# A change to a kernel

A Trainium2 kernel in Tile for eight cores. Each change is traced through the code before it is run; then its result is given, and at the end why.

## The inputs

From the reference program:

~~~python
D_MODEL = 1024
BATCH = 1
SEQ = 512
DEPTH = 2
CHUNK = 64
N_HEADS_M = 4
DH_M = 256
W_M = N_HEADS_M * DH_M
CONV_W = 4
N_HEADS_A = 8
DH_A = 128
W_A = N_HEADS_A * DH_A
N_HEADS_IDX = 8
DH_IDX = 64
IDX_W_SCALE = (N_HEADS_IDX ** -0.5) * (DH_IDX ** -0.5)
TOPK_MAX = 256
Q_BLOCK = 128
D_FF = 2816
ROPE_THETA = 10000.0
EPS = 1e-6
NEG = -1e30
FORGET_BIAS_LO = 3.0
FORGET_BIAS_HI = 6.0
SPLITS = (W_M, W_M, W_M, W_M, N_HEADS_M, N_HEADS_M, W_A, DH_A, DH_A,
          N_HEADS_IDX * DH_IDX, N_HEADS_IDX, DH_IDX, D_MODEL, D_MODEL)
N_IN = sum(SPLITS)
OFF_F = 4 * W_M + N_HEADS_M
kernel_name = 'hybrid_mlstm_dsa_sandwich_block'
_drawn_inputs = setup_float32
def setup_float32(seed: int = 0) -> dict:
    key = jax.random.key(0)
    ks = jax.random.split(key, 16)
    def nrm(k, shape, scale):
        return jax.random.normal(k, shape, jnp.float32) * scale
    def gain(k, shape):
        return 1.0 + 0.05 * jax.random.normal(k, shape, jnp.float32)
    b_in = nrm(ks[6], (DEPTH, N_IN), 0.02)
    b_in = b_in.at[:, OFF_F:OFF_F + N_HEADS_M].add(
        jnp.linspace(FORGET_BIAS_LO, FORGET_BIAS_HI, N_HEADS_M, dtype=jnp.float32))
    return {
        'x': nrm(ks[0], (BATCH, SEQ, D_MODEL), 1.0),
        'norm_mix_pre': gain(ks[1], (DEPTH, D_MODEL)),
        'norm_mix_post': gain(ks[2], (DEPTH, D_MODEL)),
        'norm_ffn_pre': gain(ks[3], (DEPTH, D_MODEL)),
        'norm_ffn_post': gain(ks[4], (DEPTH, D_MODEL)),
        'w_in': nrm(ks[5], (DEPTH, D_MODEL, N_IN), D_MODEL ** -0.5),
        'b_in': b_in,
        'conv_qk': nrm(ks[7], (DEPTH, CONV_W, 2 * W_M), CONV_W ** -0.5),
        'norm_mlstm_head': gain(ks[8], (DEPTH, W_M)),
        'norm_idx_k': gain(ks[9], (DEPTH, DH_IDX)),
        'w_branch_mlstm': nrm(ks[10], (DEPTH, W_M, D_MODEL), W_M ** -0.5),
        'w_branch_attn': nrm(ks[11], (DEPTH, W_A, D_MODEL), W_A ** -0.5),
        'w_out': nrm(ks[12], (DEPTH, D_MODEL, D_MODEL), D_MODEL ** -0.5),
        'w_ffn_gate': nrm(ks[13], (DEPTH, D_MODEL, D_FF), D_MODEL ** -0.5),
        'w_ffn_up': nrm(ks[14], (DEPTH, D_MODEL, D_FF), D_MODEL ** -0.5),
        'w_ffn_down': nrm(ks[15], (DEPTH, D_FF, D_MODEL), D_FF ** -0.5),
    }
def setup_float32(seed=0):
    import zlib
    import numpy as np
    out = dict(_drawn_inputs(seed))
    spreads = {}
    factors = {}
    for name, (base, spread) in spreads.items():
        noise = np.random.default_rng([zlib.crc32(name.encode()), seed]).standard_normal(out[name].shape)
        drawn = base * np.exp(spread * noise) if base else spread * noise
        out[name] = __import__('jax').numpy.asarray(drawn.astype(out[name].dtype))
    for name, factor in factors.items():
        out[name] = (out[name] * factor).astype(out[name].dtype)
    return out
def setup_inputs():
    return {k: jnp.asarray(v).astype(jnp.bfloat16) for k, v in setup_float32(0).items()}
~~~

## The kernel

This version passes the check below. Parts that the changes do not touch are left out, as marked.

~~~python
import contextlib
import math
import numpy as np
import ml_dtypes
import concourse.bass as bass
from concourse import mybir
from concourse.replica_groups import get_cc_xor_peer_info
BF = mybir.dt.bfloat16
F32 = mybir.dt.float32
ALU = mybir.AluOpType
ACTF = mybir.ActivationFunctionType
AX = mybir.AxisListType
G8 = [list(range(8))]
S = 512
DEPTH = 2
EPS = 1e-6
NEG = -1e30
OFF_MQ, OFF_MK, OFF_MV, OFF_MO = 0, 1024, 2048, 3072
OFF_IF = 4096
OFF_AQ = 4104
OFF_AK = 5128
OFF_GM = 5968
KVW = 840
IDX_W_SCALE = (8 ** -0.5) * (64 ** -0.5)
C8 = ("core_a", "core_b", "hbm")
CH = [q * 2 + j for j in range(2) for q in range(4)]
def input_shard_spec():
    return {
        "x": (None, C8, None),
        "w_ffn_gate": (None, None, C8),
        "w_ffn_up": (None, None, C8),
        "w_ffn_down": (None, C8, None),
    }
def _rope_table(dim):
    half = dim // 2
    inv = 10000.0 ** (-np.arange(half, dtype=np.float32) / np.float32(half))
    ang = np.arange(S, dtype=np.float32)[:, None] * inv[None, :].astype(np.float32)
    c, s = np.cos(ang).astype(np.float32), np.sin(ang).astype(np.float32)
    return np.concatenate([c, c], 1), np.concatenate([-s, s], 1)
def kernel(tc, ins, outs):
# ... lines 41 to 51 left out
        np.roll(eye, 64, axis=0),
# ... lines 53 to 62 left out
    NB = bf_np.shape[1]
# ... lines 64 to 67 left out
        for kh in range(2):
# ... lines 69 to 82 left out
    ):
        def psum(name, shape=(128, 512)):
            return pp.tile(list(shape), F32, name=name, tag="acc")
        def psum_t(shape, dt, name):
            return pt.tile(shape, dt, name=name, tag="tr")
        def f32w(name, shape=(128, 512)):
            return tp.tile(list(shape), F32, name=name, tag="f32w", bufs=5)
        tiles_of, dgs_of = {}, {}
        def small(name, shape, dt=F32, bufs=2):
            tiles_of[name] = t_ = tp.tile(list(shape), dt, name=name, tag=name, bufs=bufs)
            return t_
        def act_set(name):
            tc.keep_in_program_order(nc.scalar.preload_act_table_set(name))
        def warm(n, w=384):
            for _ in range(n):
                tc.keep_in_program_order(nc.tensor.matmul(idle[:, 0:w], lhsT=EYE, rhs=bc[:, 0:w], start=True, stop=True))
        EXP_SET = "exp_and_others"
        class InOrder:
            def __init__(self, eng):
                self.eng, self.last = eng, None
            def __getattr__(self, name):
                def issue(*a, **k):
                    with contextlib.ExitStack() as st:
                        if self.last is not None:
                            st.enter_context(tc.issue_after(self.last))
                        r = getattr(self.eng, name)(*a, **k)
                    self.last = r.ins
                    return r
                return issue
        pool, stream = InOrder(nc.gpsimd), InOrder(nc.sync)
        MANUAL = {mybir.EngineType.PE, mybir.EngineType.Activation, mybir.EngineType.DVE}
        LN_SET, RSQ_SET, SILU_SET = "natural_log_exp_and_others", "abs_reciprocal_sqrt_and_small", "silu_and_others"
        def exchange(dst, src, pattern, gather, stream):
            with tc.collective(replica_groups=G8, shared_outs=[dst], sems=1, stream=stream) as cc:
                (recv,) = cc.sems
                kw = dict(repeat=pattern) if gather else dict(rearrange=pattern)
                cc.remote_dma_broadcast_einops(dst, src, remote_sem=recv, **kw)
                cc.wait_inc(recv, 16, acquire=[dst])
        def pair_exchange(dst, src, stream):
            with tc.collective(replica_groups=G8, shared_outs=[dst], sems=1, stream=stream) as cc:
                (recv,) = cc.sems
                for arm in tc.SwitchCoreId([mybir.EngineType.Pool], n=128):
                    peer = get_cc_xor_peer_info(arm.logical, 1, node_id_4=arm.node_id_4)
                    cc.remote_dma(dst, src, remote_sem=recv, pid=peer.peer_pid, routing_id=peer.peer_routing_id, dma_engine_mask=peer.peer_dma_mask)
                cc.wait_inc(recv, 16, acquire=[dst])
        def load(dst, src):
            stream.dma_start(out=dst, in_=src)
        def load_cols(dst, src, step):
            for k in range(0, dst.shape[1], step):
                load(dst[:, k:k + step, :], src[:, k:k + step, :])
        x_in = tp.tile([64, 1024], BF, name="x_in", tag="f32w", bufs=5)
        load(x_in[:], ins["x"][0])
        bc = cp.tile([128, NB], BF, name="bc")
        blk = lambda i: bc[:, i * 128:(i + 1) * 128]
        EYE, ONES1024, ONES, ONES256, HEYE = (blk(i) for i in range(5))
        SEL = [blk(5), blk(6)]
        ROLL = blk(7)
        CAT, SAT = bc[:, 1024:1536], bc[:, 1536:2048]
        nc.scalar.dma_start(out=bc[:, 0:384], in_=bf_d[:, 0:384])
        idle = pw.tile([128, 512], F32, name="idle", tag="idle")
        grow = cp.tile([48, 128], BF, name="grow")
        rope = cp.tile([128, 384], F32, name="rope")
        CI, SI, CA, SA = rope[:, 0:64], rope[:, 64:128], rope[:, 128:256], rope[:, 256:384]
        nik_all = cp.tile([64, DEPTH, 64], BF, name="nik_all")
# ... lines 147 to 150 left out
        brow = cp.tile([1, DEPTH, KVW + 8], BF, name="brow")
        nc.scalar.dma_start(out=grow[0:16, :], in_=ins["norm_mix_pre"][:, :].rearrange("l (c p) -> (l c) p", p=128))
        fc = cp.tile([128, 576], F32, name="fc")
        gpost = cp.tile([128, DEPTH, 256], BF, name="gpost")
        TOKQ = fc[:, 448:576]
        EYEF, SELQ, TRIM, SWAP = fc[:, 0:128], fc[:, 128:192], fc[:, 192:320], fc[:, 320:448]
        NORMS = ("norm_mix_pre", "norm_ffn_pre", "norm_ffn_post")
        def indexer_weights(l):
            wl = ins["w_in"][l].rearrange("(k p) c -> p k c", p=128)
            w_kv = wp.tile([128, 8, KVW + 8], BF, name="w_kv")
            load_cols(w_kv[:, :, 256:KVW], wl[:, :, OFF_AK + 256:OFF_AK + KVW], 1)
            load(w_kv[:, :, KVW:KVW + 8], wl[:, :, OFF_IF:OFF_IF + 8])
            return w_kv
# ... lines 164 to 167 left out
        sel = cp.tile([4, 129], F32, name="sel")
        adm = cp.tile([128, 256], F32, name="adm")
        selb = cp.tile([4, 128], BF, name="selb")
        selc = cp.tile([36, 1], BF, name="selc")
        rowB = cp.tile([36, 512], BF, name="rowB")
        kcs = cp.tile([64, DEPTH, 128], F32, name="kcs")
        NP = 30
        prow = cp.tile([32, 128], BF, name="prow")
        pcol = cp.tile([128, NP], F32, name="pcol")
        gcol = cp.tile([128, 48], F32, name="gcol")
        PR = {}
        epsc = cp.tile([128, 1], F32, name="epsc")
        nc.vector.memset(epsc[:], EPS)
        l16 = cp.tile([128, 1], F32, name="l16")
        nc.vector.memset(l16[:], math.log(16.0))
        leps = cp.tile([128, 1], F32, name="leps")
        nc.vector.memset(leps[:], math.log(EPS / 2))
        ones4 = cp.tile([4, 1], F32, name="ones4")
        nc.vector.memset(ones4[:], 1.0)
        def key_tables(l_, eng):
            n_ = nik_all[:, l_, :]
            eng.tensor_tensor(out=kcs[:, l_, 0:64], in0=CI[0:64], in1=n_, op=ALU.mult)
            eng.tensor_tensor(out=kcs[:, l_, 64:96], in0=SI[0:64, 0:32], in1=n_[:, 32:64], op=ALU.mult)
            eng.tensor_tensor(out=kcs[:, l_, 96:128], in0=SI[0:64, 32:64], in1=n_[:, 0:32], op=ALU.mult)
        pid = nc.sync.partition_id()
        def more_constants():
            load(fc[:, 0:192], f32_d[:, 0:192])
            load(rope[0:64, 128:384], rope_d[bass.ds(pid * 64, 64), 128:384])
        def late_constants(part):
            if part == 0:
                load(sel[:], sel_d[bass.ds(pid, 1), :, :].rearrange("o a b -> (o a) b"))
                for h in range(2):
                    load(adm[h * 64:(h + 1) * 64, :], adm_d[bass.ds(pid, 1), h, :].broadcast_to([64, 256]))
                return
            if part == 1:
                load(bc[:, 896:NB], bf_d[:, 896:NB])
                return
            load(nmh[:], ins["norm_mlstm_head"][:, bass.ds(pid * 128, 128)].rearrange("l p -> p l"))
            load(bc[:, 384:896], bf_d[:, 384:896])
            load(fc[:, 192:576], f32_d[:, 192:576])
        def late_rows():
            return [(gpost[q * 32:(q + 1) * 32], ins["norm_mix_post"][:, q * 256:(q + 1) * 256].unsqueeze(0).broadcast_to([32, DEPTH, 256])) for q in range(4)] + [
                (grow[i * 16:(i + 1) * 16, :], ins[NORMS[i]][:, :].rearrange("l (c p) -> (l c) p", p=128)) for i in range(1, 3)]
        def interleave(small_, big):
            for i in range(max(len(small_), len(big))):
                for part in (small_, big):
                    if i < len(part):
                        load(*part[i])
# ... lines 216 to 233 left out
        def param_cols():
            ppr = psum_t([128, NP], BF, "ppr")
            nc.tensor.transpose(ppr[:], prow[0:NP, :], EYE[0:NP, 0:NP])
            nc.scalar.copy(out=pcol[:], in_=ppr[:])
        nmh = cp.tile([128, DEPTH], BF, name="nmh")
        gcol0 = cp.tile([128, 16], F32, name="gcol0")
        def gain_cols(dst, n, copy=nc.vector.tensor_copy):
            pg_ = psum_t([128, n], BF, "pgc")
            nc.tensor.transpose(pg_[:], grow[0:n, :], EYE[0:n, 0:n])
            copy(out=dst[:].rearrange("p (n j q) -> p n j q", j=2, q=4), in_=pg_[:].rearrange("p (n q j) -> p n j q", j=2, q=4))
        def gain(i, l):
            r = i * 16 + l * 8
            src = gcol0 if i == 0 else gcol
            return src[:, r:r + 8].unsqueeze(2).broadcast_to([128, 8, 32])
        def col(*key):
            return pcol[:, PR[key]:PR[key] + 1]
        xT = [ap.tile([128, 8, 32], F32, name=f"xT{hf}") for hf in range(2)]
# ... lines 251 to 253 left out
        for hf in range(2):
# ... lines 255 to 257 left out
        def square(src, hf):
            sq = small(f"sq{hf}", [128, 8, 32], BF, 1)
            nc.scalar.activation(out=sq[:], in_=src, func=ACTF.Square)
            return sq
        def inv_rms(sq, hf):
            pr = psum_t([128, 32], F32, "pr")
            for kk in range(8):
                nc.tensor.matmul(pr[:], lhsT=ONES1024, rhs=sq[:, kk, :], start=kk == 0, stop=kk == 7)
            rs = small(f"rs{hf}", [128, 32], F32, 1)
            nc.scalar.activation(out=rs[:], in_=pr[:], func=ACTF.Abs_reciprocal_sqrt, bias=epsc[:])
            return rs[:].unsqueeze(1).broadcast_to([128, 8, 32])
        def norm_in(zT, hf, g_post):
            sq = square(zT, hf)
            zg = small(f"zg{hf}", [128, 8, 32], F32, 1)
            nc.vector.tensor_tensor(out=zg[:], in0=zT, in1=g_post, op=ALU.mult)
            return zg, sq
        def norm_add(zg, sq, hf, dst):
            rs = inv_rms(sq, hf)
            nc.vector.tensor_tensor(out=zg[:], in0=zg[:], in1=rs, op=ALU.mult)
            nc.vector.tensor_tensor(out=dst, in0=xT[hf][:], in1=zg[:], op=ALU.add)
        def rope_apply(dst, src, Ct, St, n, d, P0, P1, name, eng=nc.vector):
            h = d // 2
            a = tp.tile([128, n, d], F32, name=f"ra{name}", tag=f"ra{n}_{d}")
            b = tp.tile([128, n, d], F32, name=f"rb{name}", tag=f"rb{n}_{d}")
            P = P1 - P0
            cb = Ct[P0:P1].unsqueeze(1).broadcast_to([P, n, d])
            eng.tensor_tensor(out=a[P0:P1], in0=src, in1=cb, op=ALU.mult)
            s1 = St[P0:P1, 0:h].unsqueeze(1).broadcast_to([P, n, h])
            s2 = St[P0:P1, h:d].unsqueeze(1).broadcast_to([P, n, h])
            eng.tensor_tensor(out=b[P0:P1, :, 0:h], in0=src[:, :, h:d], in1=s1, op=ALU.mult)
            eng.tensor_tensor(out=b[P0:P1, :, h:d], in0=src[:, :, 0:h], in1=s2, op=ALU.mult)
            eng.tensor_tensor(out=dst, in0=a[P0:P1], in1=b[P0:P1], op=ALU.add)
        hT = ap.tile([128, 8, 64], BF, name="hT")
        hTlo = ap.tile([128, 8, 64], BF, name="hTlo")
        def layer_pre(l, hf, h_all, zT_fn=None, g_post=None):
            hp_ = ap.tile([128, 8, 32], BF, name=f"hp{hf}")
# ... lines 294 to 314 left out
        def gathered(name):
            return ap.tile([128, 2, 8, 8, 32], BF, name=name, tag="h_all")
        def squares():
            return [wp.tile([128, 8, 1024], BF, name=n_) for n_ in ("w_bm", "w_ba", "w_o")]
# ... lines 319 to 321 left out
        for hf in (0, 1, 0, 1):
            next(pre[hf], None)
        for l in range(DEPTH):
# ... lines 325 to 331 left out
            w_m = w_m1 if l else wp.tile([128, 8, 512], BF, name="w_m", tag="w_m")
            def load_m(i, o):
                load_cols(w_m[:, :, i * 128:(i + 1) * 128], wl[:, :, bass.ds(o + pid * 128, 128)], 2)
# ... lines 335 to 337 left out
            w_ag = w_ag1 if l else wp.tile([128, 8, 384], BF, name="w_ag", tag="w_ag")
            w_aq, w_g = w_ag[:, :, 0:128], w_ag[:, :, 128:384]
            def load_square(w_, src, k0=0, k1=8, l=l):
                for k in range(k0, k1):
                    for c in range(2):
                        load(w_[:, k, c * 512:(c + 1) * 512], src[l, k * 128:(k + 1) * 128, c * 512:(c + 1) * 512])
            def load_late():
                if l == 0:
                    late_constants(1)
                load_m(2, OFF_MV)
                if l == 0:
                    late_constants(2)
                load_m(3, OFF_MO)
                for i in range(2):
                    load_cols(w_g[:, :, i * 128:(i + 1) * 128], wl[:, :, bass.ds(OFF_GM + i * 1024 + pid * 128, 128)], 2)
            def load_ffn():
                w_f2 = wp.tile([128, 8, 704], BF, name="w_f2", tag="w_m")
                w_fg, w_fu = w_f2[:, :, 0:352], w_f2[:, :, 352:704]
                load_cols(w_fg, ins["w_ffn_gate"][l].rearrange("(k p) c -> p k c", p=128), 1)
                load_cols(w_fu, ins["w_ffn_up"][l].rearrange("(k p) c -> p k c", p=128), 1)
                w_fd = wp.tile([128, 3, 1024], BF, name="w_fd", tag="w_ag")
                for kt in range(3):
                    r = 128 if kt < 2 else 96
                    for c in range(2):
                        load(w_fd[:r, kt, c * 512:(c + 1) * 512], ins["w_ffn_down"][l, kt * 128:kt * 128 + r, c * 512:(c + 1) * 512])
                return w_f2, w_fd
            def own_mm(dst, w, c0, c1, n, idx=False):
                srcs = [hT] + ([hTlo] if (hp and idx) else [])
                for si, src in enumerate(srcs):
                    for kk in range(8):
                        for g, c in enumerate((c0, c1)):
                            nc.tensor.matmul(dst[g * 64:(g + 1) * 64], lhsT=src[:, kk, :], rhs=w[:, CH[kk], c:c + n], start=si == 0 and kk == 0, stop=False)
                for g, c in enumerate((c0, c1)):
                    nc.tensor.matmul(dst[g * 64:(g + 1) * 64], lhsT=ones_row[:, 0:64], rhs=brow[0:1, l, c:c + n], start=False, stop=True)
            def proj(name, w, c0, ps_=None, k0=0, k1=8):
                ps_ = ps_ or psum(name)
                for kk in range(k0, k1):
                    nc.tensor.matmul(ps_[:], lhsT=w[:, CH[kk], c0:c0 + 128], rhs=h_all[:, :, :, kk, :], start=kk == 0, stop=kk == 7)
                return ps_[:].rearrange("p (h r t) -> p h r t", h=2, t=32)
            def proj_part(ps_, w, c0, hf, k0=0, k1=8):
                for kk in range(k0, k1):
                    nc.tensor.matmul(ps_[:, hf * 256:(hf + 1) * 256], lhsT=w[:, CH[kk], c0:c0 + 128], rhs=h_all[:, hf, :, kk, :], start=kk == 0, stop=kk == 7)
            def tokens(ps_):
                return ps_[:].rearrange("p (h r t) -> p h r t", h=2, t=32)
            def nat(t_):
                return t_.rearrange("p (r h t) -> p h r t", h=2, t=32)
            qkT = ap.tile([128, 2, 2, 512], BF, name="qkT", tag="qkT")
            pres = {}
            def conv_weights(l_, i):
                dg = small(f"dg{i}", [128, 4, 128], BF, 1)
                for j in range(4):
                    c_ = col(("cq", "ck")[i], l_, j)
                    if l_ == 0:
                        nc.scalar.activation(out=dg[:, j, :], in_=EYE, func=ACTF.Copy, scale=c_)
                    else:
                        pool.tensor_scalar_mul(out=dg[:, j, :], in0=EYE, scalar1=c_)
                dgs_of[l_, i] = dg
            def qk_evac(i, pq):
                pre = small("pre", [128, 516], BF)
                nc.gpsimd.memset(pre[:, 0:4], 0.0)
                nc.scalar.activation(out=nat(pre[:, 4:516]), in_=pq, func=ACTF.Identity, bias=col(("mq", "mk")[i], l, 0))
                pres[i] = pre
            def qk_conv(i):
                dg, pre = dgs_of[l, i], pres[i]
                pc = psum("pc")
                for j in range(4):
                    nc.tensor.matmul(pc[:], lhsT=dg[:, j, :], rhs=pre[:, 1 + j:513 + j], start=j == 0, stop=j == 3)
                nc.scalar.activation(out=qkT[:, 0, i, :], in_=pc[:], func=ACTF.Silu)
# ... lines 406 to 432 left out
            ki4 = tp.tile([64, 4, 64], BF, name="ki4")
# ... lines 434 to 445 left out
            NK = 2 if hp else 1
# ... lines 447 to 449 left out
            kip = tp.tile([128, 2, 64], BF, name="kip")
            nc.scalar.copy(out=kip[:, 0:NK], in_=ptk[:, 0:NK])
            kv_all = ap.tile([128, 4, 8, 64], BF, name="kv_all", tag="kv_all")
# ... lines 453 to 468 left out
            if hp:
                qir = tp.tile([128, 4, 64], F32, name="qir", tag="qir")
                rope_apply(qir[:], piq[:, 0:256].rearrange("p (n d) -> p n d", n=4), CI, SI, 4, 64, 0, 128, "qi")
                qi2 = tp.tile([128, 4, 2, 64], BF, name="qi2")
                nc.vector.tensor_copy(out=qi2[:, :, 0, :], in_=qir[:])
                nc.vector.tensor_tensor(out=qi2[:, :, 1, :], in0=qir[:], in1=qi2[:, :, 0, :], op=ALU.subtract)
            else:
                qi2 = tp.tile([128, 2, 2, 64], BF, name="qi2")
# ... lines 477 to 480 left out
            wsel = tp.tile([128, 4, 64], F32 if hp else BF, name="wsel")
# ... lines 482 to 488 left out
            if_all = ap.tile([4, 2, 8, 64], F32, name="if_all", tag="if_all")
            exchange(if_all[:], ifp[:], "R p j t -> S p j R t", True, "if")
            NQ = qi2.shape[1]
            def key_value():
                pkv = psum("pkv")
                own_mm(pkv[:, 0:128], w_kv, 0, 128, 128)
                return pkv
            def key_rope(pkv):
                kf = tp.tile([64, 128], F32, name="kf", tag="qir")
                nc.scalar.copy(out=kf[:], in_=pkv[0:64, 0:128])
                kv_tok = tp.tile([128, 128], BF, name="kv_tok")
                nc.scalar.copy(out=kv_tok[64:128, :], in_=pkv[64:128, 0:128])
                rope_apply(kv_tok[0:64, :].unsqueeze(1), kf[:].unsqueeze(1), CA, SA, 1, 128, 0, 64, "k", pool)
                return kv_tok
            qiT = tp.tile([128, 4, 128], BF, name="qiT")
# ... lines 504 to 514 left out
            def half_biases():
                pool.tensor_scalar_mul(out=bo2[:, 4:5], in0=col("aq", l, 0), scalar1=128 ** -0.5)
                pool.tensor_scalar_mul(out=bo2[:, 0:1], in0=col("mo", l, 0), scalar1=0.5)
                pool.tensor_scalar_mul(out=bo2[:, 2:3], in0=col("gm", l, 0), scalar1=0.5)
                pool.tensor_scalar_mul(out=bo2[:, 3:4], in0=col("ga", l, 0), scalar1=0.5)
# ... lines 520 to 523 left out
            rowA = ap.tile([4, 2, 512], F32, name="rowA", tag="zp0")
            rowM = ap.tile([4, 512], F32, name="rowM", tag="Mb")
            rowC = ap.tile([4, 2, 512], BF, name="rowC")
# ... lines 527 to 530 left out
            def decay_rows():
                pool.tensor_tensor(out=rowC[:, 0, :], in0=rowM[:], in1=rowA[:, 0, :], op=ALU.subtract)
                pool.tensor_tensor(out=rowA[:, 1, :], in0=ir, in1=rowA[:, 0, :], op=ALU.subtract)
                pool.tensor_copy(out=rowB[0:4, :], in_=rowA[:, 1, :])
                pool.tensor_tensor(out=rowB[32:36, :], in0=rowA[:, 1, :], in1=rowB[0:4, :], op=ALU.subtract)
            def floor_rows():
                pool.tensor_tensor(out=rowA[:, 1, :], in0=rowA[:, 0, :], in1=rowC[:, 0, :], op=ALU.add)
# ... lines 538 to 541 left out
            def head_sum(j):
                for kh in range(2):
                    nc.tensor.matmul(psS[kh * 64:(kh + 1) * 64, 0:256], lhsT=wsel[:, j, :], rhs=rls[j][:, kh * 256:(kh + 1) * 256], start=j == 0, stop=j == 3)
            for j in range(4):
# ... lines 546 to 555 left out
                rl = f32w("rl") if hp else tp.tile([128, 512], BF, name="rl", tag="f32w", bufs=5)
# ... lines 557 to 569 left out
            sc = ap.tile([128, 256], F32, name="sc")
            nc.vector.tensor_tensor(out=sc[:], in0=psS[:, 0:256], in1=adm[:], op=ALU.add)
            wk = ap.tile([128, 256], F32, name="wk")
            top = ap.tile([128, 128], F32, name="top")
# ... lines 574 to 599 left out
            kvp = tp.tile([128, 2, 64], BF, name="kvp")
# ... lines 601 to 608 left out
            Mb = ap.tile([128, 512], F32, name="Mb", tag="Mb")
            nc.scalar.activation(out=Mb[:], in_=pM[:], func=ACTF.Identity, bias=l16[:])
            Md = ap.tile([128, 4, 128], F32, name="Md", tag="Md")
# ... lines 612 to 617 left out
            aqb = tp.tile([128, 512], BF, name="aqb", tag="aqb")
# ... lines 619 to 622 left out
            acol = small("acol", [128, 4])
            nc.scalar.copy(out=acol[:], in_=pa[:])
            nc.scalar.activation(out=rowC[:, 1, :], in_=rowA[:, 1, :], func=ACTF.Exp, scale=-2.0, bias=leps[0:4])
            prl = psum("prl")
            nc.tensor.matmul(prl[:], lhsT=ROLL, rhs=aqb[:], start=True, stop=True)
            aq1 = tp.tile([128, 512], BF, name="aq1", tag="aq1")
            pool.tensor_tensor(out=aq1[:], in0=aqb[:], in1=CAT, op=ALU.mult)
            aq2 = tp.tile([128, 512], BF, name="aq2")
            nc.scalar.copy(out=aq2[:], in_=prl[:])
            pool.tensor_tensor(out=aq2[:], in0=aq2[:], in1=SAT, op=ALU.mult)
            qa = ap.tile([128, 8, 64], BF, name="qa")
            pool.tensor_tensor(out=qa[:].rearrange("p s t -> p (s t)"), in0=aq1[:], in1=aq2[:], op=ALU.add)
            q_all = ap.tile([128, 8, 64], BF, name="q_all")
            exchange(q_all[:], qa[:], "R p S t -> S p R t", False, "q")
            pvf = proj("pvf", w_m, 256)
            sTs, dws = {}, {}
            def ml_decay(st):
                W = 512 - st * 128
                dw = f32w("dw")
                nc.scalar.activation(out=dw[:, 0:128], in_=Md[:, st, :], func=ACTF.Exp, scale=-1.0, bias=acol[:, st:st + 1])
                if W > 128:
                    nc.scalar.activation(out=dw[:, 128:W], in_=Mb[:, st * 128 + 128:512], func=ACTF.Exp, scale=-1.0, bias=acol[:, st:st + 1])
                dws[st] = dw
            def ml_score(st):
                W = 512 - st * 128
                pS = psum("pS")
                for d in range(2):
                    nc.tensor.matmul(pS[:, 0:W], lhsT=qkT[:, d, 1, st * 128:(st + 1) * 128], rhs=qkT[:, d, 0, st * 128:512], start=d == 0, stop=d == 1)
                sb = small("sb", [128, 512], BF)
                nc.scalar.copy(out=sb[:, 0:W], in_=pS[:, 0:W])
                sT = small("sT", [128, 512], BF, 4)
                pool.tensor_tensor(out=sT[:, 0:W], in0=sb[:, 0:W], in1=dws[st][:, 0:W], op=ALU.mult)
                sTs[st] = sT
            acc = {}
            def ml_sum(st):
                W = 512 - st * 128
                if st == 0:
                    acc["n"], acc["d"] = psum("pn"), idle
                sT = sTs[st]
                nc.tensor.matmul(acc["n"][:, st * 128:512], lhsT=vt[:, st, :], rhs=sT[:, 0:W], start=st == 0, stop=st == 3)
                nc.tensor.matmul(acc["d"][:, st * 128:512], lhsT=ONES, rhs=sT[:, 0:W], start=st == 0, stop=st == 3)
            vA = ap.tile([128, 4, 128], BF, name="vA")
            def attn_v():
                pva = psum_t([128, 4, 128], BF, "pva")
                for j in range(4):
                    nc.tensor.transpose(pva[:, j, :], kv_all[:, 1, 2 * j:2 * j + 2, :], EYE)
                return pva
            def den_floor():
                pem = psum("pem")
                nc.tensor.matmul(pem[:], lhsT=selb[:], rhs=rowC[:, 1, :], start=True, stop=True)
                return pem
            gps = {}
            def gate_mm(i, w_, c0, k0, k1):
                if k0 == 0:
                    gps[i] = psum("pg")
                for kk in range(k0, k1):
                    nc.tensor.matmul(gps[i][:], lhsT=w_[:, CH[kk], c0:c0 + 128], rhs=h_all[:, :, :, kk, :], start=kk == 0, stop=kk == 7)
            def gate_src(i):
                return gps[i][:].rearrange("p (h r t) -> p h r t", h=2, t=32)
            gp = ap.tile([128, 8, 2, 64], BF, name="gp")
            def gate_act(i):
                gth = f32w("gth")
                nc.scalar.activation(out=nat(gth[:]), in_=gate_src(i), func=ACTF.Tanh, scale=0.5, bias=bo2[:, 2 + i:3 + i])
                return gth
            def gate_half(i, gth):
                pool.tensor_scalar(out=gp[:, :, i, :], in0=gth[:].rearrange("p (s t) -> p s t", s=8), scalar1=0.5, scalar2=0.5, op0=ALU.mult, op1=ALU.add)
            og = ap.tile([128, 512], F32, name="og")
            def output_gate():
                nc.scalar.activation(out=nat(og[:]), in_=gate_src("o"), func=ACTF.Tanh, scale=0.5, bias=bo2[:, 0:1])
            def output_half():
                pool.tensor_scalar(out=og[:], in0=og[:], scalar1=1.0, scalar2=bo2[:, 1:2], op0=ALU.add, op1=ALU.mult)
            pool.tensor_scalar_mul(out=bo2[:, 1:2], in0=nmh[:, l:l + 1], scalar1=0.5)
            ml_decay(0)
            ml_decay(1)
            gate_mm("o", w_m, 384, 0, 4 if l == 0 else 8)
            vf = tp.tile([128, 512], BF, name="vf", tag="vf")
            nc.scalar.activation(out=nat(vf[:]), in_=pvf, func=ACTF.Identity, bias=col("mv", l, 0))
            ml_decay(2)
            ml_decay(3)
            pvt = psum_t([128, 4, 128], BF, "pvt")
            for t in range(4):
                nc.tensor.transpose(pvt[:, t, :], vf[:, t * 128:(t + 1) * 128], EYE)
            vt = ap.tile([128, 4, 128], BF, name="vt")
            if l > 0:
                output_gate()
            nc.scalar.copy(out=vt[:], in_=pvt[:])
            ml_score(0)
            ml_score(1)
            if l > 0:
                gate_mm(0, w_g, 0, 0, 4)
            else:
                gate_mm("o", w_m, 384, 4, 5)
            psw = psum_t([128, 128], F32, "psw")
            nc.tensor.matmul(psw[:], lhsT=SWAP, rhs=top[:], start=True, stop=True)
            mm2 = tp.tile([128, 128], F32, name="mm2")
            nc.vector.scalar_tensor_tensor(out=mm2[:], in0=psw[:], scalar=-1e29, in1=top[:, ::-1], op0=ALU.max, op1=ALU.max)
            thr = small("thr", [128, 1])
            nc.vector.tensor_reduce(out=thr[:], in_=mm2[:], axis=AX.X, op=ALU.min)
            mb = ap.tile([128, 256], BF, name="mb")
            nc.vector.tensor_scalar(out=mb[:], in0=sc[:], scalar1=thr[:], scalar2=NEG, op0=ALU.is_lt, op1=ALU.mult)
            if l == 0:
                gate_mm("o", w_m, 384, 5, 8)
                output_gate()
            for st in range(2, 4):
                ml_score(st)
            pva = attn_v()
            nc.vector.tensor_copy(out=vA[:], in_=pva[:])
            output_half()
            if l > 0:
                gate_mm(0, w_g, 0, 4, 6)
            PT = [ap.tile([128, 4, 2, 128], BF, name=f"PT{a}") for a in range(2)]
            haT = [ap.tile([128, 4, 64], BF, name=f"haT{a}") for a in range(2)]
            pls, pes = {}, {}
            def attn_logits(g):
                pl = psum("pl")
                for kh in range(2):
                    c = slice(kh * 256, (kh + 1) * 256)
                    nc.tensor.matmul(pl[:, c], lhsT=q_all[:, 2 * g:2 * g + 2, :], rhs=kT[:, c], start=True, stop=False)
                    nc.tensor.matmul(pl[:, c], lhsT=SEL[kh], rhs=mb[:], start=False, stop=True)
                pls[g] = pl
            def attn_exp(g):
                pl = pls[g]
                nb = small("nb", [128, 1], F32, 4)
                nc.vector.tensor_reduce(out=nb[:], in_=pl[:], axis=AX.X, op=ALU.max, negate=True)
                pe = small("pe", [128, 512], BF, 4)
                sm = small("sm", [128, 1], F32, 4)
                nc.scalar.activation(out=pe[:], in_=pl[:], func=ACTF.Exp, bias=nb[:], accum_out=sm[:])
                pes[g] = (pe, sm)
            def attn_scale(g):
                pe, sm = pes[g]
                ri = small("ri", [128, 1])
                nc.vector.reciprocal(out=ri[:], in_=sm[:])
                nc.vector.tensor_scalar_mul(out=pe[:], in0=pe[:], scalar1=ri[:])
            def attn_transpose(g):
                t_ = psum_t([128, 4, 128], BF, "PTp")
                for s_ in range(4):
                    nc.tensor.transpose(t_[:, s_, :], pes[g][0][:, s_ * 128:(s_ + 1) * 128], EYE)
                nc.vector.tensor_copy(out=PT[g // 2][:, :, g % 2, :], in_=t_[:])
            def attn_pv(a):
                pho = psum("pho")
                for st in range(4):
                    nc.tensor.matmul(pho[:, 0:256], lhsT=vA[:, st, :], rhs=PT[a][:, st, :, :], start=st == 0, stop=st == 3)
                nc.vector.tensor_copy(out=haT[a][:].rearrange("p k t -> p (k t)"), in_=pho[:, 0:256])
            for g in range(4):
                attn_logits(g)
            if l > 0:
                gate_mm(0, w_g, 0, 6, 8)
            attn_exp(0)
            attn_exp(1)
            attn_exp(2)
            attn_scale(0)
            attn_exp(3)
            for st in range(4):
                ml_sum(st)
            pn, pd = acc["n"], acc["d"]
            attn_scale(1)
            attn_transpose(0)
            un = tp.tile([128, 512], BF, name="un", tag="vf")
            nc.scalar.copy(out=un[:], in_=pn[:])
            usp = ap.tile([128, 8, 2, 64], BF, name="usp", tag="aq2")
            pool.tensor_tensor(out=usp[:, :, 0, :], in0=og[:].rearrange("p (r t) -> p r t", t=64), in1=un[:].rearrange("p (r t) -> p r t", t=64), op=ALU.mult)
            p2 = f32w("p2")
            nc.scalar.activation(out=p2[:], in_=pd[:], func=ACTF.Square, scale=math.sqrt(EPS / 2))
            attn_scale(2)
            gi, gc = (0, 0) if l == 0 else (1, 128)
            gate_mm(gi, w_g, gc, 0, 2)
            attn_transpose(1)
            attn_scale(3)
            pem = den_floor()
            d2 = tp.tile([128, 512], BF, name="d2", tag="aqb")
            nc.vector.tensor_tensor(out=d2[:], in0=p2[:], in1=pem[:], op=ALU.max)
            sqn = tp.tile([128, 512], BF, name="sqn", tag="aq1")
            nc.scalar.activation(out=sqn[:], in_=pn[:], func=ACTF.Square)
            gate_mm(gi, w_g, gc, 2, 6)
            attn_transpose(2)
            attn_transpose(3)
            pq2 = psum("pq2")
            nc.tensor.matmul(pq2[:], lhsT=ONES256, rhs=sqn[:], start=True, stop=False)
            nc.tensor.matmul(pq2[:], lhsT=EYE, rhs=d2[:], start=False, stop=True)
            nc.scalar.copy(out=usp[:, :, 1, :], in_=pq2[:].rearrange("p (r t) -> p r t", t=64))
            us_all = ap.tile([128, 8, 2, 64], BF, name="us_all")
            exchange(us_all[:], usp[:], "R p S e t -> S p R e t", False, "u")
            gate_mm(gi, w_g, gc, 6, 8)
            gate_half(0, gate_act(0))
            if l == 0:
                gate_mm(1, w_g, 128, 0, 8)
            gate_half(1, gate_act(1))
            attn_pv(0)
            attn_pv(1)
            g_all = ap.tile([128, 8, 2, 64], BF, name="g_all")
            exchange(g_all[:], gp[:], "R p S g t -> S p R g t", False, "g")
            act_set(RSQ_SET)
            if l == 0:
                key_tables(1, pool)
                gain_cols(gcol, 48, nc.scalar.copy)
            def quarter_mm(pb, w_, src, k0=0, k1=8):
                for k in range(k0, k1):
                    lhs, row = src(k)
                    for q in range(4):
                        nc.tensor.matmul(pb[q * 32:(q + 1) * 32, 0:256], lhsT=lhs, rhs=w_[:, row, q * 256:(q + 1) * 256], start=k == 0, stop=k == 7, tile_position=(0, q * 32))
                return pb
            gv = g_all[:].rearrange("p (q j) g t -> p g j q t", j=2)
            yT = [ap.tile([128, 8, 32], BF, name=f"yT{hf}") for hf in range(2)]
            pbs = {}
            def branch_mm(hf, bi, k0=0, k1=8):
                ts = slice(hf * 32, (hf + 1) * 32)
                if k0 == 0:
                    pbs[hf, bi] = psum("pb")
                if bi == 0:
                    quarter_mm(pbs[hf, bi], w_bm, lambda k: (um[hf][:, k // 2, k % 2, :], k), k0, k1)
                else:
                    quarter_mm(pbs[hf, bi], w_ba, lambda k: (haT[k // 4][:, k % 4, ts], k), k0, k1)
            def branch_gate(hf, bi, first):
                ts = slice(hf * 32, (hf + 1) * 32)
                br = small("br", [128, 256], BF)
                nc.scalar.copy(out=br[:], in_=pbs[hf, bi][:, 0:256])
                yield
                tb = psum_t([128, 2, 128], BF, "tb")
                for j in range(2):
                    nc.tensor.transpose(tb[:, j, :], br[:, j * 128:(j + 1) * 128], EYE)
                tv = tb[:].rearrange("p j (q t) -> p j q t", q=4)
                yv = yT[hf][:].rearrange("p (j q) t -> p j q t", j=2)
                if first:
                    nc.vector.tensor_tensor(out=yv, in0=tv, in1=gv[:, bi, :, :, ts], op=ALU.mult)
                else:
                    y2 = small("y2", [128, 2, 4, 32], BF)
                    nc.vector.tensor_tensor(out=y2[:], in0=tv, in1=gv[:, bi, :, :, ts], op=ALU.mult)
                    nc.vector.tensor_tensor(out=yv, in0=yv, in1=y2[:], op=ALU.add)
            f_all = gathered("f_all")
            def mixer_out(hf):
                pz = psum("pz")
                for k0 in (0, 4):
                    quarter_mm(pz, w_o, lambda k: (yT[hf][:, k, :], CH[k]), k0, k0 + 4)
# ... lines 856 to 858 left out
                ssq = small("ssq", [128, 1])
                nc.scalar.activation(out=br[:], in_=pz[:, 0:256], func=ACTF.Square, accum_out=ssq[:])
                yield
                ptq = psum_t([128, 1], F32, "ptq")
                nc.tensor.matmul(ptq[:], lhsT=TOKQ, rhs=ssq[:], start=True, stop=True)
                rst = small("rst", [128, 1])
                nc.scalar.activation(out=rst[:], in_=ptq[:], func=ACTF.Abs_reciprocal_sqrt, bias=epsc[:])
                nc.vector.scalar_tensor_tensor(out=br[:], in0=pz[:, 0:256], scalar=rst[:], in1=gpost[:, l, :], op0=ALU.mult, op1=ALU.mult)
                yield
                tz = psum_t([128, 2, 128], BF, "tz")
                for j in range(2):
                    nc.tensor.transpose(tz[:, j, :], br[:, j * 128:(j + 1) * 128], EYE)
                nc.vector.tensor_tensor(out=xT[hf][:], in0=xT[hf][:], in1=tz[:].rearrange("p j (q t) -> p (j q) t", q=4), op=ALU.add)
                xg = small(f"xg{hf}", [128, 8, 32], F32, 1)
                pool.tensor_tensor(out=xg[:], in0=xT[hf][:], in1=gain(1, l), op=ALU.mult)
# ... lines 874 to 876 left out
                fp = ap.tile([128, 8, 32], BF, name=f"fp{hf}")
                nc.vector.tensor_tensor(out=fp[:], in0=xg[:], in1=rs, op=ALU.mult)
                exchange(f_all[:, hf], fp[:], "R p k t -> S p R k t", True, f"f{hf}")
            branch_mm(0, 1)
            branch_mm(1, 1)
            sv = us_all[:, :, 1, :].rearrange("p (h e) t -> p h e t", e=2)
            tot = tp.tile([128, 4, 64], F32, name="tot")
            nc.vector.tensor_tensor(out=tot[:], in0=sv[:, :, 0, :], in1=sv[:, :, 1, :], op=ALU.add)
            nc.scalar.activation(out=tot[:], in_=tot[:], func=ACTF.Abs_reciprocal_sqrt)
            um = [ap.tile([128, 4, 2, 32], BF, name=f"um{hf}") for hf in range(2)]
            for hf in range(2):
                ts = slice(hf * 32, (hf + 1) * 32)
                nc.vector.tensor_tensor(out=um[hf][:], in0=us_all[:, :, 0, ts].rearrange("p (h e) t -> p h e t", e=2), in1=tot[:, :, ts].unsqueeze(2).broadcast_to([128, 4, 2, 32]), op=ALU.mult)
            bg = {(hf, bi): branch_gate(hf, bi, bi == 1) for hf in range(2) for bi in range(2)}
            next(bg[0, 1])
            branch_mm(0, 0)
            next(bg[0, 1], None)
            next(bg[0, 0])
            branch_mm(1, 0, 0, 2)
# ... lines 896 to 916 left out
            gT = [ap.tile([128, 3, 256], BF, name=f"gT{hf}", tag=("Mb", "Md")[hf]) for hf in range(2)]
            def ffn_up(hf):
                def up_mm(ps, c0, m, p0, t0, tn):
                    for kk in range(8):
                        nc.tensor.matmul(ps[p0:p0 + m, 0:tn], lhsT=w_f2[:, CH[kk], c0:c0 + m], rhs=f_all[:, hf, t0 // 32:(t0 + tn) // 32, kk, :], start=kk == 0, stop=kk == 7, tile_position=(0, p0))
                def glu(ps_g, ps_u, pg, pu, m, po, ft, t0, tn):
                    sg = f32w("sg", (128, 256))
                    nc.scalar.activation(out=sg[po:po + m, 0:tn], in_=ps_g[pg:pg + m, 0:tn], func=ACTF.Silu)
                    nc.vector.tensor_tensor(out=gT[hf][po:po + m, ft, t0:t0 + tn], in0=sg[po:po + m, 0:tn], in1=ps_u[pu:pu + m, 0:tn], op=ALU.mult)
                for ft in range(2):
                    pgf, puf = psum("pgf"), psum("puf")
                    up_mm(pgf, ft * 128, 128, 0, 0, 256)
                    up_mm(puf, 352 + ft * 128, 128, 0, 0, 256)
                    glu(pgf, puf, 0, 0, 128, 0, ft, 0, 256)
                pa_, pb_ = psum("pgf"), psum("puf")
                for kk in range(8):
                    for g in range(2):
# ... lines 934 to 942 left out
            z_alls = [ap.tile([128, 8, 8, 32], BF, name=f"z_all{hf}", tag=("qkT" if hf == 0 else "kv_all")) for hf in range(2)]
            def ffn_down(hf):
                zp = ap.tile([128, 8, 8, 32], BF, name=f"zp{hf}", tag=f"zp{hf}")
                for kp in range(4):
                    last = hf == 1 and kp == 3
                    pdn = psum("pdn")
                    for i in range(2):
                        if last and i == 1:
                            pdn2 = psum("pdn")
                        kk = 2 * kp + i
                        for kt in range(3):
# ... lines 954 to 957 left out
                    if last:
                        nc.vector.tensor_copy(out=dst[:, 0:1], in_=src[:, 0:1])
                        nc.scalar.copy(out=dst[:, 1:2], in_=pdn2[:].rearrange("p (k s t) -> p k s t", k=2, t=32)[:, 1:2])
                    elif kp % 2 == 0:
                        nc.vector.tensor_copy(out=dst, in_=src)
                    else:
                        nc.scalar.copy(out=dst, in_=src)
                if hf and l + 1 < DEPTH:
                    w_ag1 = wp.tile([128, 8, 384], BF, name="w_ag", tag="w_ag")
                    nc.scalar.copy(out=w_m1[:, 0, 128:129], in_=zp[:, 7, 7, 31:32])
                    load_cols(w_m1[:, :, 128:256], wn[:, :, bass.ds(OFF_MK + pid * 128, 128)], 2)
                    load_cols(w_ag1[:, :, 0:128], wn[:, :, bass.ds(OFF_AQ + pid * 128, 128)], 2)
                exchange(z_alls[hf][:], zp[:], "R p S k t -> S p R k t", False, f"z{hf}")
                return w_ag1 if hf and l + 1 < DEPTH else None
            def ffn_zT(hf):
                warm(2 * hf)
                pz2 = psum("pz2")
                for r in range(8):
                    nc.tensor.matmul(pz2[:, 0:256], lhsT=HEYE, rhs=z_alls[hf][:, r, :, :], start=r == 0, stop=r == 7)
                return pz2[:, 0:256].rearrange("p (k t) -> p k t", t=32)
# ... lines 978 to 982 left out
            if l + 1 < DEPTH:
                w_m1 = wp.tile([128, 8, 512], BF, name="w_m", tag="w_m")
# ... lines 985 to 994 left out
            else:
# ... lines 996 to 999 left out
                for hf in range(2):
                    zg, sq = zsq[hf]
                    xb = tp.tile([128, 8, 32], BF, name=f"xb{hf}", tag=f"xg{hf}")
# ... lines 1003 to 1010 left out
                    x_all = ap.tile([128, 8, 256], BF, name=f"x_all{hf}", tag=f"zp{hf}")
# ... lines 1012 to 1017 left out
~~~

## The check

Each version is built for the chip and then run in the instruction-level simulator with its race detector on. The run must end, and the outputs must be finite and agree with the reference within bounds. A version can fail by a data race, a semaphore race, a deadlock, NaN or inf, wrong values, a read of memory that it has not written, or a refusal by the build. The simulator fills memory that was never written with NaN and refuses most reads of bytes that still belong to an earlier tile. Tile gives a tile its slot at its first write; tiles of one tag take their slots in the order in which the code first writes them, while other ready work may be reordered; a deadlock over slots is found when the kernel is built.

## Change 1, to the kernel above

~~~diff
--- before.py
+++ after.py
@@ -709,44 +709,29 @@
             ml_score(0)
             ml_score(1)
             if l > 0:
+                ml_score(2)
+                ml_score(3)
                 gate_mm(0, w_g, 0, 0, 4)
-            else:
-                gate_mm("o", w_m, 384, 4, 5)
-            psw = psum_t([128, 128], F32, "psw")
-            nc.tensor.matmul(psw[:], lhsT=SWAP, rhs=top[:], start=True, stop=True)
-            mm2 = tp.tile([128, 128], F32, name="mm2")
-            nc.vector.scalar_tensor_tensor(out=mm2[:], in0=psw[:], scalar=-1e29, in1=top[:, ::-1], op0=ALU.max, op1=ALU.max)
-            thr = small("thr", [128, 1])
-            nc.vector.tensor_reduce(out=thr[:], in_=mm2[:], axis=AX.X, op=ALU.min)
-            mb = ap.tile([128, 256], BF, name="mb")
-            nc.vector.tensor_scalar(out=mb[:], in0=sc[:], scalar1=thr[:], scalar2=NEG, op0=ALU.is_lt, op1=ALU.mult)
-            if l == 0:
-                gate_mm("o", w_m, 384, 5, 8)
-                output_gate()
-            for st in range(2, 4):
-                ml_score(st)
-            pva = attn_v()
-            nc.vector.tensor_copy(out=vA[:], in_=pva[:])
-            output_half()
-            if l > 0:
-                gate_mm(0, w_g, 0, 4, 6)
             PT = [ap.tile([128, 4, 2, 128], BF, name=f"PT{a}") for a in range(2)]
             haT = [ap.tile([128, 4, 64], BF, name=f"haT{a}") for a in range(2)]
             pls, pes = {}, {}
             def attn_logits(g):
-                pl = psum("pl")
+                pls[g] = psum("pl")
+                nc.tensor.matmul(pls[g][:], lhsT=q_all[:, 2 * g:2 * g + 2, :], rhs=kT, start=True, stop=True)
+            def attn_mask():
+                pmk = psum("pmk")
                 for kh in range(2):
-                    c = slice(kh * 256, (kh + 1) * 256)
-                    nc.tensor.matmul(pl[:, c], lhsT=q_all[:, 2 * g:2 * g + 2, :], rhs=kT[:, c], start=True, stop=False)
-                    nc.tensor.matmul(pl[:, c], lhsT=SEL[kh], rhs=mb[:], start=False, stop=True)
-                pls[g] = pl
+                    nc.tensor.matmul(pmk[:, kh * 256:(kh + 1) * 256], lhsT=SEL[kh], rhs=mb[:], start=True, stop=True)
+                mk = ap.tile([128, 512], BF, name="mk", tag="um0")
+                nc.scalar.copy(out=mk[:], in_=pmk[:])
+                return mk
             def attn_exp(g):
-                pl = pls[g]
+                lm = f32w("lm")
                 nb = small("nb", [128, 1], F32, 4)
-                nc.vector.tensor_reduce(out=nb[:], in_=pl[:], axis=AX.X, op=ALU.max, negate=True)
+                nc.vector.tensor_tensor_reduce(out=lm[:], in0=pls[g][:], in1=mk[:], scale=-1.0, scalar=3e38, op0=ALU.add, op1=ALU.min, accum_out=nb[:])
                 pe = small("pe", [128, 512], BF, 4)
                 sm = small("sm", [128, 1], F32, 4)
-                nc.scalar.activation(out=pe[:], in_=pl[:], func=ACTF.Exp, bias=nb[:], accum_out=sm[:])
+                nc.scalar.activation(out=pe[:], in_=lm[:], func=ACTF.Exp, scale=-1.0, bias=nb[:], accum_out=sm[:])
                 pes[g] = (pe, sm)
             def attn_scale(g):
                 pe, sm = pes[g]
@@ -763,10 +748,30 @@
                 for st in range(4):
                     nc.tensor.matmul(pho[:, 0:256], lhsT=vA[:, st, :], rhs=PT[a][:, st, :, :], start=st == 0, stop=st == 3)
                 nc.vector.tensor_copy(out=haT[a][:].rearrange("p k t -> p (k t)"), in_=pho[:, 0:256])
-            for g in range(4):
-                attn_logits(g)
-            if l > 0:
-                gate_mm(0, w_g, 0, 6, 8)
+            psw = psum_t([128, 128], F32, "psw")
+            nc.tensor.matmul(psw[:], lhsT=SWAP, rhs=top[:], start=True, stop=True)
+            mm2 = tp.tile([128, 128], F32, name="mm2")
+            nc.vector.scalar_tensor_tensor(out=mm2[:], in0=psw[:], scalar=-1e29, in1=top[:, ::-1], op0=ALU.max, op1=ALU.max)
+            thr = small("thr", [128, 1])
+            nc.vector.tensor_reduce(out=thr[:], in_=mm2[:], axis=AX.X, op=ALU.min)
+            mb = ap.tile([128, 256], BF, name="mb")
+            nc.vector.tensor_scalar(out=mb[:], in0=sc[:], scalar1=thr[:], scalar2=NEG, op0=ALU.is_lt, op1=ALU.mult)
+            if l == 0:
+                ml_score(2)
+                ml_score(3)
+            pva = attn_v()
+            nc.vector.tensor_copy(out=vA[:], in_=pva[:])
+            attn_logits(0)
+            attn_logits(1)
+            mk = attn_mask()
+            attn_logits(2)
+            attn_logits(3)
+            if l == 0:
+                gate_mm("o", w_m, 384, 4, 8)
+                output_gate()
+            else:
+                gate_mm(0, w_g, 0, 4, 8)
+            output_half()
             attn_exp(0)
             attn_exp(1)
             attn_exp(2)
@@ -797,9 +802,8 @@
             attn_transpose(2)
             attn_transpose(3)
             pq2 = psum("pq2")
-            nc.tensor.matmul(pq2[:], lhsT=ONES256, rhs=sqn[:], start=True, stop=False)
-            nc.tensor.matmul(pq2[:], lhsT=EYE, rhs=d2[:], start=False, stop=True)
-            nc.scalar.copy(out=usp[:, :, 1, :], in_=pq2[:].rearrange("p (r t) -> p r t", t=64))
+            nc.tensor.matmul(pq2[:], lhsT=ONES256, rhs=sqn[:], start=True, stop=True)
+            nc.vector.tensor_tensor(out=usp[:, :, 1, :], in0=pq2[:].rearrange("p (r t) -> p r t", t=64), in1=d2[:].rearrange("p (r t) -> p r t", t=64), op=ALU.add)
             us_all = ap.tile([128, 8, 2, 64], BF, name="us_all")
             exchange(us_all[:], usp[:], "R p S e t -> S p R e t", False, "u")
             gate_mm(gi, w_g, gc, 6, 8)
@@ -883,7 +887,7 @@
             tot = tp.tile([128, 4, 64], F32, name="tot")
             nc.vector.tensor_tensor(out=tot[:], in0=sv[:, :, 0, :], in1=sv[:, :, 1, :], op=ALU.add)
             nc.scalar.activation(out=tot[:], in_=tot[:], func=ACTF.Abs_reciprocal_sqrt)
-            um = [ap.tile([128, 4, 2, 32], BF, name=f"um{hf}") for hf in range(2)]
+            um = [ap.tile([128, 4, 2, 32], BF, name=f"um{hf}", tag=f"um{hf}") for hf in range(2)]
             for hf in range(2):
                 ts = slice(hf * 32, (hf + 1) * 32)
                 nc.vector.tensor_tensor(out=um[hf][:], in0=us_all[:, :, 0, ts].rearrange("p (h e) t -> p h e t", e=2), in1=tot[:, :, ts].unsqueeze(2).broadcast_to([128, 4, 2, 32]), op=ALU.mult)
~~~

### Trace

1. The hunks, in order.
 - (a) For `l > 0`, `ml_score(2)` and `ml_score(3)` move before `gate_mm(0, w_g, 0, 0, 4)`. This touches tags acc, sb and sT.
 - (b) The `psw`/`mm2`/`thr`/`mb` block, `attn_v`, the rest of gate "o", and `output_half` move later.
 - (c) `attn_logits` becomes one 512-column matmul with `rhs=kT`.
 - (d) New `attn_mask`: an acc tile `pmk`, and an SBUF tile `mk` under tag `um0`.
 - (e) `attn_exp` uses `tensor_tensor_reduce` into `lm`, tag f32w.
 - (f) New order: logits 0, 1, mask, logits 2, 3, then the gate.
 - (g) `pq2` is one matmul; `d2` is added by Vector, which writes `usp[:, :, 1, :]`.
 - (h) `um` tiles get explicit tags `um0` and `um1`.

2. Names. `attn_exp` reads `mk`, bound by `mk = attn_mask()` before the first `attn_exp(0)`. The `mk` inside `attn_mask` is local and returned. `mb` is written by `nc.vector.tensor_scalar(...)` before `attn_mask()` runs. `vA` is written before `attn_pv`. `output_half` reads `og` after `output_gate()`: at l=0 directly before it, at l=1 before `nc.scalar.copy(out=vt[:]...)`. `bo2[:, 1:2]` is written earlier on the same pool chain. All names are bound and written in time.

3. Acc slots at l=0. The bufs count is in a left-out line. PSUM has 8 banks, `idle` takes one and tag tr at least one, so acc has at most 6. Is there a cycle with gate "o" open longer?
 - `gps["o"]` is live from `gate_mm("o", w_m, 384, 0, 4)`.
 - `pS` 0 to 3 come and go with their `sb` copies.
 - Then come pl0, pl1 and pmk: 4 live. pl2 makes 5.
 - pl3 would be the sixth, but `nc.scalar.copy(out=mk[:], in_=pmk[:])` frees pmk. That copy needs only the two mask matmuls, issued before pl2. Live after pl3: pg and four pl, which is 5.
 - `output_gate()` then frees pg, and `pn` takes it.

4. With only 4 acc slots, pl2 would take pmk's slot and pl3 would wait for pl0's release. That release is the Vector read in `attn_exp(0)`, which needs pl0, `mk` and an f32w slot, none of which depends on pl3. So 4 slots form no cycle either, even with every engine in program order.

5. Acc slots at l=1. Gate "o" has been read by `output_gate()` before `ml_score(0)`. Then pS0 to pS3 pass, pg 0 opens, pl0, pl1, pmk, pl2, pl3. The peak is again 5 once pmk is freed. `pn` waits for pl0's reader, Vector in `attn_exp(0)`, which precedes `ml_sum`. The removed version also held pg 0 and four pl together here.

6. f32w, 5 slots. First writes run dw0 to dw3, lm0, lm1, lm2, lm3, p2, gth, gth. lm0 takes the fifth slot, lm1 needs dw0 freed by the sT0 multiply on pool. The sT multiplies come before any lm on each layer and before `output_half` in the pool chain. p2 can take a slot that sT3 or exp(0) frees. Earlier `rl` tiles are read by `head_sum`, whose result `psS` feeds `sc`, before the moved block. sb has 2 slots: sb2 waits for sT0; sT has 4 slots, and all four live until `ml_sum`. No wait points forward in a cycle.

7. Tag tr: psw is read by `mm2`, pva by the `vA` copy, both before any `PTp`. The order psw then pva is the former order.

8. The `um0` tag. `mk` is 1024 bytes per partition, `um[0]` is 4*2*32*2 = 512. Even with one slot: mk(l=0) is last read by `attn_exp(3)`, before um0 is first written; um0(l=0) is last read by `branch_mm(0, 0, ...)`, before mk(l=1). Alternation is in program order, so no stale read or cycle. Growth is about 512 bytes if `um0` had its own slot already; the total cannot be formed from the printed lines.

9. Logits matmul. Output [128, 512] fp32 is 2048 bytes, one bank; lhsT is 2*64 = 128 columns. `kT` is defined in a left-out line; formerly it was sliced as `kT[:, c]` to columns 0:256 and 256:512, so it has 512 columns. Whether it is a tile or a view is not shown; a refusal because of a bare tile cannot be derived.

10. Mask matmuls: both halves have start=True in one bank. Does the second start harm the first? The Trainium skill's PSUM page says a `first_mm` matmul clears bits and not data over the bank. Nothing accumulates afterwards, so columns 0:256 stay. Values are 0 or -1e30 times SEL entries, finite in bf16.

11. `tensor_tensor_reduce`: in0 is PSUM, in1 is SBUF bf16, so one PSUM tensor input, as the PSUM page allows. With scale applied before the reduction, lm = -(logit + mask), nb = min(lm, 3e38) = -max(logit + mask). 3e38 is under the fp32 maximum. `Exp` of -1*lm + nb is exp(logit + mask - max), the former value. A masked entry gives 1e30 in lm, exp 0. Every row has its own admissible key if thresholding keeps one, as before. Would the answer differ if scale came after the reduction? Then nb would hold a minimum and exp would vanish. The Trainium skill does not say which; the written form (scale -1 with min and seed +3e38) is consistent only with scale first.

12. The seed: 3e38 is neutral for min, while every row has finite lm. `pe` rows therefore have maximum 1 and `sm` at least 1, so `reciprocal` is finite.

13. Bank sharing: ACT reads pmk while PE writes pl2 in another slot; each acc tile has a whole bank. pl0 is now read by Vector only; ACT reads `lm` in SBUF. The former reader pair on one bank is gone.

14. Hunk (g). `pq2` = ONES256 times sqn; Vector adds `d2` (bf16 [128,512] viewed as 8 by 64). pq2 is the sole PSUM input and the output is SBUF. The former EYE matmul added the same d2 in fp32; the sum is rounded once to bf16 in both. `usp[:, :, 0, :]` is a disjoint half written by pool. The `u` exchange reads all of `usp` after both writers.

15. Gate "o" at l=0 now runs trips kk 0-3, then 4-7, start only at kk=0, stop at kk=7. Between them PE writes other banks only, so the set bits in pg's bank remain. Gate 0 at l=1 runs 0-3 then 4-8 likewise; `gate_mm(gi...)` at l=1 uses gi=1, so no trip repeats. At l=0 gi=0 begins at k 0 in full. Coverage is complete.

16. Exchanges. `q_all` is awaited by PE earlier relative to the gate work, yet its sender `qa` is computed from earlier projections and depends on none of the moved matmuls. No semaphore or exchange is added or reordered against another one.

17. Weighing. No fault was followed to a failure. The riskiest new access is Vector's fused reduction reading `pls[g]` and `mk`, closed by `mk = attn_mask()` before `attn_exp(0)` and by one PSUM input only. Residual doubts are the instruction's scale order, the form of `kT`, and the 512 bytes. The forecast is a pass.

Verdict before the run: it passes the check (chance of passing: 80 in 100).

### Result

The version passed the check.

## Why change 1 passed

A near version read memory that it had not written, or went out of bounds:

~~~text
concourse.bass_interp.WorkerFailure: Worker process crashed during simulation: 4 (exit code 1), 5 (exit code 1), 6 (exit code 1)
Worker 4 raised RuntimeError: Attempt to read data for sbuf tensor og_856 (id: 99) accessed memory that's uninitialized
(The other workers' errors are in this exception's `raised`, and on stderr.)
~~~

From that version to this one:

~~~diff
--- before.py
+++ after.py
@@ -767,5 +767,4 @@
             attn_logits(2)
             attn_logits(3)
-            output_half()
             if l == 0:
                 gate_mm("o", w_m, 384, 4, 8)
@@ -773,4 +772,5 @@
             else:
                 gate_mm(0, w_g, 0, 4, 8)
+            output_half()
             attn_exp(0)
             attn_exp(1)
~~~

The easiest place to break the change is the new position of `output_half()`. It runs `pool.tensor_scalar(out=og[:], in0=og[:], ...)`, an in-place update whose input has to be written first. The only other printed writer is the Tanh in `output_gate()`.

At l=0, `output_gate()` now stands after the logits, inside `if l == 0:` and behind `gate_mm("o", w_m, 384, 4, 8)`. The passing version calls `output_half()` after that branch, so Tanh writes all 512 columns of `og` before Pool reads them.

The near version differs only in calling `output_half()` before the `if`. At l=0 no write of `og` precedes that read in the code, so no earlier write exists for a dependency to order it behind. The message names `og_856` as "uninitialized", which fits this read. It names no instruction, but the two versions differ only in the place of this call, and no other printed line reads `og` before it at l=0. At l=1 the earlier `if l > 0: output_gate()` would cover even the near order, so layer 0 is the exposed case.

The deciding rule, that memory must be written before it is read, comes from the check's text and the message.

The other new values also hold: `mk` is assigned before `attn_exp(0)`, and the fused reduction takes one tensor from PSUM, within the PSUM page's limit.

The trace in hindsight. Step 2 decided it: it places `output_half()` after `output_gate()` at l=0 and after the earlier call at l=1; the near version breaks the order at l=0.

Step 15 is false in "Gate 0 at l=1 runs 0-3 then 4-8": `range(4, 8)` gives kk 4 to 7. Step 5's "`pn` waits for pl0's reader" is not established: with a sixth acc slot beside its own peak of 5, `pn` need not wait, and the count is not printed. For the same reason step 3's "`pn` takes it" is not established: at l=0 `pn` may get a slot other than the one that `output_gate()` frees.

Steps 3 to 5 rested on the left-out acc count, step 9 on the left-out `kT`, and step 11 guessed that the scale comes before the reduction. The pass settles that `rhs=kT` builds, the space fits and no slot deadlock occurs, and in the simulator that the values agree. It settles nothing about the chip.

To carry over. When a change moves an in-place update such as `output_half()` around a branch that holds its producer, check for each layer that the producer's call still precedes it in the code.
